# A change to a kernel

A Trainium2 kernel in Tile. Each change is traced through the code before it is run; then its result is given, and at the end why.

## The inputs

From the reference program:

~~~python
D_MODEL = 2048
BATCH = 1
SEQ = 128
DEPTH = 2
DEC_BATCH = 1
DEC_SEQ = 256
PAST_LEN = 128
GRID_W = 64
HEAD_DIM = 128
N_Q_HEADS = 8
N_KV_HEADS = 2
Q_PER_KV = N_Q_HEADS // N_KV_HEADS
ATT_WIDTH = N_Q_HEADS * HEAD_DIM
KV_WIDTH = N_KV_HEADS * HEAD_DIM
CONV_WIDTH = D_MODEL - ATT_WIDTH
CONF_WIDTH = 31
SHORT_WIDTH = 3
WINDOW = 128
Q_BLOCK = 128
ROPE_THETA = 10000.0
EPS = 1e-6
NEG_INF = -1e30
IN0 = 3 * CONV_WIDTH + 2 * ATT_WIDTH + 2 * KV_WIDTH
IN1 = 4 * CONV_WIDTH + 2 * ATT_WIDTH + 2 * KV_WIDTH
kernel_name = "hybrid_dit_prefix_context_step"
_drawn_inputs = setup_inputs
def setup_inputs(seed: int = 0) -> dict:
    key = jax.random.key(seed)
    ks = iter(jax.random.split(key, 40))
    f32 = jnp.float32
    def nrm(shape, scale):
        return jax.random.normal(next(ks), shape, f32) * scale
    def gain(n):
        return 1.0 + nrm((n,), 0.02)
    d = D_MODEL
    kv_shape = (DEC_BATCH, PAST_LEN, N_KV_HEADS, HEAD_DIM)
    return {
        "x_prompt": nrm((BATCH, SEQ, d), 1.0),
        "x_sample": nrm((DEC_BATCH, DEC_SEQ, d), 1.0),
        "cache_k0": nrm(kv_shape, 1.0),
        "cache_v0": nrm(kv_shape, 1.0),
        "cache_k1": nrm(kv_shape, 1.0),
        "cache_v1": nrm(kv_shape, 1.0),
        "c": nrm((DEC_BATCH, d), 1.0),
        "c_ctx": nrm((d,), 1.0),
        "mod_w0": nrm((d, 3 * d), 0.5 * d ** -0.5),
        "mod_b0": nrm((3 * d,), 0.01),
        "norm_g0": gain(d),
        "w_in0": nrm((d, IN0), d ** -0.5),
        "conv_w0": nrm((CONF_WIDTH, CONV_WIDTH), CONF_WIDTH ** -0.5),
        "conv_b0": nrm((CONV_WIDTH,), 0.01),
        "ln_g0": gain(CONV_WIDTH),
        "ln_b0": nrm((CONV_WIDTH,), 0.01),
        "q_norm_g0": gain(HEAD_DIM),
        "k_norm_g0": gain(HEAD_DIM),
        "w_out0": nrm((d, d), d ** -0.5),
        "mod_w1": nrm((d, 3 * d), 0.5 * d ** -0.5),
        "mod_b1": nrm((3 * d,), 0.01),
        "norm_g1": gain(d),
        "w_in1": nrm((d, IN1), d ** -0.5),
        "sink1": nrm((N_Q_HEADS,), 0.5),
        "short_w1": nrm((SHORT_WIDTH, CONV_WIDTH), SHORT_WIDTH ** -0.5),
        "w_out1": nrm((d, d), d ** -0.5),
        "final_norm_g": gain(d),
    }
def setup_inputs(seed=0):
    import zlib
    import numpy as np
    out = dict(_drawn_inputs(seed))
    spreads = {}
    factors = {'cache_k0': 8.0,
     'cache_v0': 8.0,
     'cache_k1': 8.0,
     'cache_v1': 6.589,
     'mod_b0': 4.294,
     'norm_g0': 2.989,
     'conv_b0': 8.0,
     'ln_g0': 8.0,
     'ln_b0': 26.677,
     'q_norm_g0': 8.0,
     'k_norm_g0': 2.889,
     'mod_b1': 4.314,
     'norm_g1': 2.85,
     'sink1': 64.0,
     'final_norm_g': 8.547}
    for name, (base, spread) in spreads.items():
        noise = np.random.default_rng([zlib.crc32(name.encode()), seed]).standard_normal(out[name].shape)
        drawn = base * np.exp(spread * noise) if base else spread * noise
        out[name] = __import__('jax').numpy.asarray(drawn.astype(out[name].dtype))
    for name, factor in factors.items():
        out[name] = (out[name] * factor).astype(out[name].dtype)
    return out
~~~

## The kernel

This version passes the check below. Parts that the changes do not touch are left out, as marked.

~~~python
from contextlib import ExitStack, contextmanager
import numpy as np
import concourse.bass as bass
import concourse.bacc as bacc
import concourse.tile as tile
from concourse import mybir
from concourse._compat import with_exitstack
from concourse.bass_utils import run_bass_kernel_spmd
F32 = mybir.dt.float32
F32R = mybir.dt.float32r
AF = mybir.ActivationFunctionType
ALU = mybir.AluOpType
# ... lines 13 to 16 left out
P = 128
D = 2048
KC = D // P
T = 384
TS = T + 2
NT = 3
SEQ = 128
DEC = 256
HD = 128
NH = 8
NKV = 2
CW = 1024
CONF = 31
HALF = CONF // 2
PADW = HALF + SEQ + HALF + DEC + HALF
CVW = PADW - 2 * HALF
# ... lines 33 to 39 stand in the diff
def trunk(ctx: ExitStack, tc: tile.TileContext, d: dict, o: dict):
# ... lines 41 to 47 stand in the diff
    ps_aux = ctx.enter_context(tc.tile_pool(name="ps_aux", bufs=2, space=PSUM))
    ps_gv = ctx.enter_context(tc.tile_pool(name="ps_gv", bufs=1, space=PSUM))
    def aux(name):
        return ps_aux.tile([P, 512], F32, tag="aux", name=name)
    def acc(name):
        return ps_acc.tile([P, 512], F32, tag="acc", name=name)
    ident = const.tile([P, P], F32, name="ident")
    nc.sync.dma_start(ident, d["ident"])
    def rows(tile_, at, start, name):
        src = d[name]
        if len(src.shape) == 2:
            src = src[0]
        n = src.shape[0] // P
        start(tile_[at:at + n, :], src.rearrange("(k p) -> k p", p=P))
        return at + n
    row0 = tmp.tile([96, P], F32, tag="wk", name="row0", bufs=4)
# ... lines 64 to 67 left out
    ones = const.tile([P, P], F32, name="ones")
    nc.vector.memset(ones, 1.0)
    mhalf = const.tile([P, 16], F32, name="mhalf")
    nc.vector.memset(mhalf, -0.5)
    cst = const.tile([P, KC, 32], F32, name="cst")
# ... lines 73 to 90 left out
    def side_load(dst, src):
        ins = nc.gpsimd.dma_start(dst, src).ins
        if order["hold"] is not None:
            tc.add_manual_dep(ins, order["hold"].name, SYNC, reason="side loads wait")
    def vcol(name, i):
        return vecs[name][:, i:i + 1]
    order = {"last": None, "split": None, "hold": None}
    def sync_load(dst, src):
        ins = nc.sync.dma_start(dst, src).ins
        if order["last"] is not None:
            tc.add_manual_dep(ins, order["last"].name, NOSYNC, reason="load order")
        order["last"] = ins
    def load_w(w, k0, nk, f0, nf, raw=None):
        if raw is None:
            raw = wp.tile([P, nk, nf], F32, tag="raw", name="raw")
        sync_load(raw, w[k0 * P:(k0 + nk) * P, f0:f0 + nf].rearrange("(k p) f -> p k f", p=P))
        return raw
    base = tc.cur_priority
    mods = {}
    ring = {"slots": [], "n": 0}
    def ring_slot():
        if not ring["slots"]:
            return None
        ring["n"] += 1
        return ring["slots"][ring["n"] % len(ring["slots"])]
    def gemv_block(w, f0, nf, stat, done):
        nk = 2048 // nf
        st = {}
        def unit(u):
            if u == 0:
                st["ps"] = ps_gv.tile([P, 512], F32, tag="gv", name="gv")
# ... lines 122 to 133 stand in the diff
                nc.scalar.copy(gs[:, :nf], ps[:, :nf])
                done(gs, ps)
        return [lambda u=u: unit(u) for u in range(KC // nk)]
    def mod_tile(layer, part):
        m = const.tile([P, KC, 2], F32, name=f"mod{layer}{part}")
        mods[layer, part] = m
        return m
    def mod_finish(layer, part, sl, parts):
        n = sl.stop - sl.start
        b = vecs[f"mod_b{layer}"][:, 16 * part:16 * part + 16]
        gn = vecs[f"norm_g{layer}"]
        dst = mods[layer, part][:, sl, :]
        if parts is not None:
            nc.vector.tensor_reduce(dst, parts, AX.X, ALU.add)
        bb = b[:, sl].unsqueeze(2).broadcast_to([P, n, 2])
        nc.vector.tensor_tensor(dst, dst, bb, ALU.add)
        if part == 1:
            gg = gn[:, sl].unsqueeze(2).broadcast_to([P, n, 2])
            nc.vector.scalar_tensor_tensor(dst, dst, 1.0, gg, ALU.add, ALU.mult)
    def mod_part(layer, part, widths=(512, 512, 512, 512), f0=0):
        if (layer, part) not in mods:
            mod_tile(layer, part)
        def consume(f0, nf, gs, pc):
            n = nf // P
            for i in range(n):
                nc.tensor.transpose(pc[:, i * P:(i + 1) * P], gs[:, i * P:(i + 1) * P], ident)
            sl = slice(f0 // P, (f0 + nf) // P)
            mod_finish(layer, part, sl, pc[:, :nf].rearrange("p (k g r) -> p k r g", g=4, r=32)[:, :, 0:2, :])
        units = []
        for nf in widths:
            units += gemv_block(d[f"mod_w{layer}"], part * D + f0, nf, cst,
# ... lines 165 to 182 stand in the diff
                    for g in range(2):
                        if k == 0:
                            nc.vector.tensor_scalar(av[:, g], raw[:, i], cst[:, k, g:g + 1], None, ALU.mult)
# ... lines 186 to 191 stand in the diff
                for i in range(4):
                    nc.tensor.transpose(pc[:, i * P:(i + 1) * P], av[:, g, i * P:(i + 1) * P], ident)
# ... lines 194 to 199 stand in the diff
    def bcast_cols(rs, name):
        pb = aux(name)
        for t in range(NT):
            dg = tmp.tile([P, P], F32, tag="diag", name="diag")
            nc.vector.tensor_scalar(dg, ident, rs[:, t:t + 1], None, ALU.mult)
            nc.tensor.matmul(pb[:, t * P:(t + 1) * P], lhsT=ones, rhs=dg, start=True, stop=True)
        rb = tmp.tile([P, T], F32, tag="rb", name="rb", bufs=1)
        nc.scalar.copy(rb, pb[:, :T])
        return rb
    def col_sums(av, name):
        pc = aux(name)
        for t in range(NT):
            nc.tensor.matmul(pc[:, t:t + 1], lhsT=av[:, t * P:(t + 1) * P], rhs=ones[:, :1], start=True, stop=True)
        ss = small.tile([P, NT], F32, tag="ss3", name="ss3")
        nc.vector.tensor_copy(ss, pc[:, :NT])
        return ss
    xT = big.tile([P, KC, T], F32, tag="bigA", name="xT")
    xss = const.tile([P, NT, 8], F32, name="xss")
    def x_piece(i, k0, n):
        xp = big.tile([P, NT, n * P], F32, tag="att", name="xp", bufs=3)
        sync_load(xp[:, 0, :], d["x_prompt"][0, :, k0 * P:(k0 + n) * P])
        sync_load(xp[:, 1:, :], d["x_sample"][0, :, k0 * P:(k0 + n) * P].rearrange("(t p) f -> p t f", p=P))
        for k in range(n):
            px = aux("xt_ps")
            for t in range(NT):
                nc.tensor.transpose(px[:, t * P:(t + 1) * P], xp[:, t, k * P:(k + 1) * P], ident)
            nc.vector.tensor_copy(xT[:, k0 + k, :], px[:, :T])
        for t in range(NT):
            nc.scalar.activation(xp[:, t, :], xp[:, t, :], AF.Square, accum_out=xss[:, t, i:i + 1])
    hhi = big.tile([P, KC, TS], F32R, name="hhi")
    hlo = big.tile([P, KC, TS], F32R, name="hlo")
# ... lines 231 to 247 stand in the diff
    bg = {"rate": 0.0, "due": 0.0}
    def pump():
        bg["due"] += bg["rate"]
        while bg["due"] >= 1.0 - 1e-6 and gemv_q:
            bg["due"] -= 1.0
            gemv_q.pop(0)()
    @contextmanager
# ... lines 255 to 262 left out
    def later(n):
        p = tc.cur_priority
        tc.cur_priority = p + n
        try:
            yield
        finally:
            tc.cur_priority = p + 1
# ... lines 270 to 284 stand in the diff
                    tt = slice(t * P, (t + 1) * P)
                    for n, (x, y) in enumerate(((hhi, hi), (hhi, lo), (hlo, hi))):
                        nc.tensor.matmul(pp[t], lhsT=x[:, k, tt], rhs=y[:, i, :],
                                         start=(k == k_first and n == 0), stop=(k == k_last and n == 2))
    def proj_tok(w, f0, evac, between=None, units=(0, 1, 2, 3), before=None):
        pp = [acc(f"pt{t}") for t in range(NT)]
        for u in units:
            if before:
                before(u)
            tok_unit(pp, w, u, f0, 4 * units[0], 4 * units[-1] + 3)
            if between:
                between()
            else:
                pump()
        for t in range(NT):
            evac(t, pp[t])
# ... lines 301 to 309 stand in the diff
                        fj = slice(j * P, (j + 1) * P)
                        for m, (x, y) in enumerate(((hi, hhi), (hi, hlo), (lo, hhi))):
                            nc.tensor.matmul(pp[j][:, :n], lhsT=x[:, i, fj], rhs=y[:, k, :n],
                                             start=(k == 8 * units[0] and m == 0),
                                             stop=(k == 8 * units[-1] + 7 and m == 2))
                for _ in range(FILL):
                    if fill_q:
                        fill_q.pop(0)()
# ... lines 318 to 338 stand in the diff
                rv = rope[:, 1, t, :].rearrange("p (a b c) -> p a b c", a=2, b=2)
                gv = gqk[:, i, :].rearrange("p (a b c) -> p a b c", a=2, b=2)
                ov = grope[:, i, 1, t, :].rearrange("p (a b c) -> p a b c", a=2, b=2)
                for b in range(2):
                    nc.vector.tensor_tensor(ov[:, :, b, :], rv[:, :, b, :], gv[:, :, 1 - b, :], ALU.mult)
    def rope_apply(dst, src, nh, cos, sin, w):
        cb = cos.unsqueeze(1).broadcast_to([P, nh, HD])
        sv = src.rearrange("p h (a b c) -> p h a b c", a=2, b=2)
        wv = w.rearrange("p h (a b c) -> p h a b c", a=2, b=2)
        nv = sin.rearrange("p (a b c) -> p a b c", a=2, b=2)
        for b in range(2):
            nc.vector.tensor_tensor(wv[:, :, :, b, :], sv[:, :, :, 1 - b, :],
                                    nv[:, :, b, :].unsqueeze(1).broadcast_to([P, nh, 2, 32]), ALU.mult)
        nc.vector.tensor_tensor(dst, src, cb, ALU.mult)
        nc.vector.tensor_tensor(dst, dst, w, ALU.add)
# ... lines 354 to 360 stand in the diff
        for h in range(NKV):
            nc.tensor.transpose(pk[:, h * P:(h + 1) * P], kc[:, h * HD:(h + 1) * HD], ident)
        nc.scalar.copy(kT[:, :, P:2 * P], pk[:, :2 * P].rearrange("p (h c) -> p h c", h=2))
        return kT, v
    def nat_tiles():
        return [big.tile([P, NH + NKV, HD], F32, tag="att", name=f"nat{t}", bufs=3) for t in range(NT)]
    KCOL = (0, 2 * P, 3 * P)
    VSLOT = (0, 2, 3)
    def qkv_tile(layer, t, kT, v, nat, mix, base):
# ... lines 370 to 376 stand in the diff
            nc.vector.tensor_reduce(ss, sq, AX.X, ALU.add)
            rs = small.tile([P, NH + NKV], F32, tag="rs", name="rs")
            rstd_from(rs, ss, NH + NKV, HD)
            nc.vector.tensor_tensor(x, x, rs.unsqueeze(2).broadcast_to([P, NH + NKV, HD]), ALU.mult)
            for i, h0, h1 in ((1, NH, NH + NKV), (0, 0, NH)):
                xx = x[:, h0:h1, :]
                if t == 0:
                    nc.vector.tensor_tensor(xx, xx, gqk[:, i, :].unsqueeze(1).broadcast_to([P, h1 - h0, HD]), ALU.mult)
                else:
                    rope_apply(xx, xx, h1 - h0, grope[:, i, 0, t - 1, :], grope[:, i, 1, t - 1, :], rw[:, h0:h1, :])
        elif t > 0:
            rope_apply(x, x, NH + NKV, rope[:, 0, t - 1, :], rope[:, 1, t - 1, :], rw)
        if t == 0:
            side_load(o[f"new_k{layer}"].rearrange("b s h d -> (b s) h d"), x[:, NH:, :])
            side_load(o[f"new_v{layer}"].rearrange("b s h d -> (b s) (h d)"), v[:, 0, :])
        pk = aux("kT_ps")
        for h in range(NKV):
            nc.tensor.transpose(pk[:, h * P:(h + 1) * P], x[:, NH + h, :], ident)
        nc.scalar.copy(kT[:, :, KCOL[t]:KCOL[t] + P], pk[:, :2 * P].rearrange("p (h c) -> p h c", h=2))
        for q in range(2):
            pq = aux("qT_ps")
            for i in range(4):
                nc.tensor.transpose(pq[:, i * P:(i + 1) * P], x[:, 4 * q + i, :], ident)
            nc.scalar.activation(mix[:, base + 4 * q:base + 4 * q + 4, t * P:(t + 1) * P],
                                 pq.rearrange("p (h c) -> p h c", h=4), AF.Copy, scale=float(HD) ** -0.5)
    def attend(layer, t, kv, kT, v, mix, base):
        nk = 1 if t == 0 else 3
        c0 = 0 if t == 0 else P
        slots = (0,) if t == 0 else (1, 2, 3)
        h0 = base + 4 * kv
        nm = small.tile([P, 4], F32, tag="nm", name="nm")
        den = small.tile([P, 4], F32, tag="den", name="den")
        pr = big.tile([P, 4, 3 * P], F32, tag="att", name="pr", bufs=3)
        for h in range(4):
            ps = aux("s_ps")[:, :nk * P]
            nc.tensor.matmul(ps, lhsT=mix[:, h0 + h, t * P:(t + 1) * P], rhs=kT[:, kv, c0:c0 + nk * P],
# ... lines 413 to 419 stand in the diff
            nc.scalar.activation(pr[:, h, :nk * P], ps, AF.Exp, bias=nm[:, h:h + 1], accum_out=den[:, h:h + 1])
        if layer == 1:
            se = small.tile([P, 4], F32, tag="se", name="se")
            nc.vector.tensor_tensor(se, nm, sink[:, 4 * kv:4 * kv + 4], ALU.add)
            nc.scalar.activation(se, se, AF.Exp)
            nc.vector.tensor_tensor(den, den, se, ALU.add)
        nc.vector.reciprocal(den, den)
        for h in range(4):
            nc.scalar.activation(pr[:, h, :nk * P], pr[:, h, :nk * P], AF.Copy, scale=den[:, h:h + 1])
        pT = big.tile([P, 3, 512], F32, tag="att", name="pT", bufs=3)
        for j in range(nk):
# ... lines 431 to 435 left out
        for j in range(nk):
            nc.tensor.matmul(po, lhsT=v[:, slots[j], kv * HD:(kv + 1) * HD], rhs=pT[:, j, :],
                             start=(j == 0), stop=(j == nk - 1))
        nc.scalar.copy(mix[:, h0:h0 + 4, t * P:(t + 1) * P], po.rearrange("p (h c) -> p h c", h=4))
    def qkv_evacs(v, nat, rs=None):
        def put(dst, ps, t):
            if rs is None:
                nc.scalar.copy(dst, ps)
            else:
                nc.scalar.activation(dst, ps, AF.Copy, scale=rs[:, t:t + 1])
# ... lines 446 to 456 left out
        for g, c0, c1 in GROUPS:
            nc.scalar.activation(out[:, c0:c1], ps[:, c0:c1], func, bias=b[:, g:g + 1])
    def gate_mul(mix, base, bias=False):
        def ev(c):
            def go(j, ps):
# ... lines 462 to 467 left out
                nc.vector.tensor_tensor(m, m, sg, ALU.mult)
            return go
        return ev
    def out_proj(layer, w, mix, units, each=None):
        gate = mods[layer, 2]
        for u in units:
            for k in range(8 * u, 8 * u + 8):
                split(hhi[:, k, :T], hlo[:, k, :T], mix[:, k, :])
        for fb in range(8):
            def ev(j, ps, fb=fb):
                f = 2 * fb + j
                for g, c0, c1 in GROUPS:
                    nc.vector.scalar_tensor_tensor(xT[:, f, c0:c1], ps[:, c0:c1], gate[:, f, g:g + 1], xT[:, f, c0:c1],
                                                   ALU.mult, ALU.add)
                if each:
                    each(f)
            proj_feat(w, 256 * fb, ev, units)
    def square_sum():
        av = tmp.tile([P, T], F32, tag="sacc", name="sacc", bufs=1)
        def each(f):
            if f == 0:
                nc.scalar.activation(av, xT[:, f, :], AF.Square)
            else:
                s = tmp.tile([P, T], F32, tag="wk", bufs=4, name="sqf")
                nc.scalar.activation(s, xT[:, f, :], AF.Square)
                nc.gpsimd.tensor_tensor(av, av, s, ALU.add)
        return av, each
    w0 = d["w_in0"]
# ... lines 496 to 512 stand in the diff
    k0 = 0
    for j, nf in enumerate(widths):
        n = nf // P
        with first():
            x_piece(j, k0, n)
            for _ in range(2048 // (2048 // nf * P)):
# ... lines 519 to 525 stand in the diff
            order["hold"] = order["split"]
    load_vectors()
    load_tables()
    ss0 = small.tile([P, NT], F32, tag="ss3", name="ss0")
    nc.vector.tensor_reduce(ss0, xss[:, :, :len(widths)], AX.X, ALU.add)
    rs0 = const.tile([P, NT], F32, name="rs0")
    rstd_from(rs0, ss0, NT, D)
    rb0 = bcast_cols(rs0, "rb0")
    kT, v = qkv_state(0)
    nat = nat_tiles()
    eq0, eq1, ekv = qkv_evacs(v, nat, rs0)
    for t in range(NT):
        eq0(t, pq[0][t])
        eq1(t, pq[1][t])
    cw = const.tile([P, 8, 34], F32, name="cw")
    for h in range(4):
        crow = tmp.tile([34, 256], F32, tag="cv", name="crow", bufs=2)
        side_load(crow[:31, :], d["conv_w0"][:, 256 * h:256 * h + 256])
        side_load(crow[31:34, :], d["short_w1"][:, 256 * h:256 * h + 256])
# ... lines 545 to 548 left out
    order["hold"] = None
    shift_q = mod_part(0, 0)
    lead = [6, 5, 5, 0]
    def some_shifts():
        with first():
            for _ in range(lead.pop(0)):
                shift_q.pop(0)()
# ... lines 556 to 565 stand in the diff
        for g, ts in ((0, (0,)), (1, (1, 2))):
            nc.tensor.matmul(pb, lhsT=selb[:, g, :], rhs=gs, start=True, stop=True)
            for t in ts:
                if b < 2:
                    x = nat[t][:, 4 * b:4 * b + 4, :]
                    nc.vector.tensor_tensor(x, x, pb.rearrange("p (h c) -> p h c", h=4), ALU.add)
                else:
                    x = nat[t][:, NH:, :]
                    nc.vector.tensor_tensor(x, x, pb[:, :256].rearrange("p (h c) -> p h c", h=2), ALU.add)
                    x = v[:, VSLOT[t], :]
                    nc.vector.tensor_tensor(x, x, pb[:, 256:], ALU.add)
    bias_q = [f for b in range(3) for f in gemv_block(w0, 3072 + 512 * b, 512, sst, lambda gs, ps, b=b: add_bias(b, gs, ps))]
    apad = big.tile([P, 8, PADW], F32, tag="apad", name="apad")
    nc.gpsimd.memset(apad, 0.0)
    def attention0():
        for t in range(NT):
            qkv_tile(0, t, kT, v, nat, mix, 8)
        for t in range(NT):
            for kv in range(NKV):
                attend(0, t, kv, kT, v, mix, 8)
    def conv_steps(c):
        st = {}
        def tap(j):
            if j == 0:
                st["o"] = tmp.tile([P, CVW], F32, tag="cv", name="cv", bufs=2)
                nc.vector.tensor_scalar(st["o"], apad[:, c, 0:CVW], cw[:, c, 0:1], vcol("conv_b0", c), ALU.mult, ALU.add)
            else:
                nc.vector.scalar_tensor_tensor(st["o"], apad[:, c, j:j + CVW], cw[:, c, j:j + 1], st["o"], ALU.mult, ALU.add)
        def done():
            nc.scalar.copy(apad[:, c, 0:SEQ], st["o"][:, 0:SEQ])
# ... lines 596 to 602 stand in the diff
            sg = tmp.tile([P, T], F32, tag="wk", bufs=4, name="sgb")
            biased(sg, ps, AF.Sigmoid, shift_bias(ps))
            sgs.append(sg)
        def ev_ga(j, ps, sgs=sgs, fb=fb):
            c = 2 * fb + j
            b = shift_bias(ps)
            for g, c0, c1 in GROUPS:
                p0 = HALF if g == 0 else HALF + S0
                nc.vector.scalar_tensor_tensor(apad[:, c, p0:p0 + c1 - c0], ps[:, c0:c1], b[:, g:g + 1], sgs[j][:, c0:c1],
                                               ALU.add, ALU.mult)
            with later(LATER):
                for f in conv_steps(c):
                    f()
        proj_feat(w0, 1024 + 256 * fb, ev_gb, n=TS)
# ... lines 617 to 624 stand in the diff
        for c in range(2, 8):
            nc.gpsimd.tensor_tensor(av, av, apad[:, c, :T], ALU.add)
        pm = aux("mean")
        nc.tensor.matmul(pm[:, :T], lhsT=ones, rhs=av, start=True, stop=True)
        ln["m"] = tmp.tile([P, T], F32, tag="rb", name="mean", bufs=1)
        nc.scalar.activation(ln["m"], pm[:, :T], AF.Copy, scale=1.0 / CW)
    def ln_center(c):
        nc.vector.tensor_tensor(apad[:, c, :T], apad[:, c, :T], ln["m"], ALU.subtract)
        if c == 0:
            ln["v"] = tmp.tile([P, T], F32, tag="sacc", name="lvar", bufs=1)
            nc.scalar.activation(ln["v"], apad[:, c, :T], AF.Square)
        else:
            s = tmp.tile([P, T], F32, tag="wk", bufs=4, name="sql")
            nc.scalar.activation(s, apad[:, c, :T], AF.Square)
            nc.gpsimd.tensor_tensor(ln["v"], ln["v"], s, ALU.add)
    def ln_rstd():
        ss = col_sums(ln["v"], "lnv")
        rs = small.tile([P, NT], F32, tag="rs3", name="rsl")
        rstd_from(rs, ss, NT, CW)
        ln["r"] = bcast_cols(rs, "rbl")
# ... lines 645 to 650 stand in the diff
    ln_rstd()
    for c in range(8):
        ln_out(c)
    for fb in range(4):
        def ev_a(j, ps, fb=fb):
            biased(mix[:, 2 * fb + j, :], ps, AF.Silu, shift_bias(ps))
# ... lines 657 to 670 stand in the diff
    drain(gemv_q)
    for k in range(8):
        make_h(1, k)
    split(hhi[:, :, T:], hlo[:, :, T:], mods[1, 0])
    ss1 = col_sums(av, "ss1")
    rs1 = small.tile([P, NT], F32, tag="rs3", name="rs1")
    rstd_from(rs1, ss1, NT, D)
    rb1 = bcast_cols(rs1, "rb1")
    mix = big.tile([P, KC, T], F32, tag="bigB", name="mix1")
    w1 = d["w_in1"]
    kT, v = qkv_state(1)
    epad = big.tile([P, 8, PADW], F32, tag="apad", name="epad")
    nc.gpsimd.memset(epad, 0.0)
    def short_conv(c):
        e = epad[:, c, :]
        b = HALF - 1
        cv = tmp.tile([P, CVW], F32, tag="cv", name="cv1", bufs=2)
        nc.vector.tensor_scalar(cv, e[:, b:b + CVW], cw[:, c, 31:32], None, ALU.mult)
        nc.vector.scalar_tensor_tensor(cv, e[:, b + 1:b + 1 + CVW], cw[:, c, 32:33], cv, ALU.mult, ALU.add)
        for g, c0, c1 in GROUPS:
            f0 = 0 if g == 0 else S0
            nc.vector.scalar_tensor_tensor(mix[:, 8 + c, c0:c1], e[:, b + 2 + f0:b + 2 + f0 + c1 - c0], cw[:, c, 33:34],
                                           cv[:, f0:f0 + c1 - c0], ALU.mult, ALU.add)
    def scale_x(dst, k):
        for g, c0, c1 in GROUPS:
            ins = nc.vector.scalar_tensor_tensor(dst[:, c0:c1], xT[:, k, c0:c1], mods[1, 1][:, k, g:g + 1], rb1[:, c0:c1],
                                                 ALU.mult, ALU.mult).ins
            tc.add_manual_dep(ins, order["split"].name, NOSYNC, reason="weights first")
    def shift_split(src, k):
        for g, c0, c1 in GROUPS:
# ... lines 701 to 704 left out
    def conv_pair(fb, free):
        dcs = []
        def ev_dc(j, ps):
            s = tmp.tile([P, T], F32, tag="wk", bufs=4, name="dcs")
            if free:
                b = shift_bias(ps)
                nc.vector.tensor_tensor(s, ps[:, :T], rb1, ALU.mult)
# ... lines 712 to 715 left out
        def ev_dx(j, ps):
            c = 2 * fb + j
            if free:
                b = shift_bias(ps)
                x = tmp.tile([P, T], F32, tag="wk", bufs=4, name="dxs")
                nc.vector.tensor_tensor(x, ps[:, :T], rb1, ALU.mult)
            for g, c0, c1 in GROUPS:
                p0 = HALF if g == 0 else HALF + S0
                e = epad[:, c, p0:p0 + c1 - c0]
                if free:
                    nc.vector.scalar_tensor_tensor(e, x[:, c0:c1], b[:, g:g + 1], dcs[j][:, c0:c1], ALU.add, ALU.mult)
                else:
                    nc.vector.tensor_tensor(e, ps[:, c0:c1], dcs[j][:, c0:c1], ALU.mult)
            short_conv(c)
        kw = dict(units=(1, 0), n=TS) if free else {}
        proj_feat(w1, 3584 + 256 * fb, ev_dc, **kw)
        proj_feat(w1, 4608 + 256 * fb, ev_dx, **kw)
    spare = [big.tile([P, 2, T], F32, tag="att", name="spare", bufs=3) for _ in range(2)]
    order1 = (*range(8, KC), *range(8))
    scaled = {k: spare[k // 2 - 4][:, k % 2, :] if 8 <= k < 12 else mix[:, k, :] for k in order1}
    conv_pair(0, True)
    fill_q.extend((lambda k=k: scale_x(scaled[k], k)) for k in order1)
    conv_pair(1, True)
    nat = nat_tiles()
    eq0, eq1, ekv = qkv_evacs(v, nat)
    late = (2, 3, 0, 1)
    proj_tok(w1, 0, eq0, units=late,
# ... lines 743 to 748 stand in the diff
        for kv in range(NKV):
# ... lines 750 to 756 stand in the diff
            nc.vector.tensor_tensor(m, ps[:, :T], m, ALU.mult)
        return go
    for fb in range(4):
        proj_feat(w1, 2560 + 256 * fb, ev_db(2 * fb))
# ... lines 761 to 769 stand in the diff
    side_load(frow, d["final_norm_g"].rearrange("(k p) -> k p", p=P))
    pg = aux("gfT")
    nc.tensor.transpose(pg[:, :KC], frow, ident[:KC, :KC])
    nc.vector.tensor_copy(gf, pg[:, :KC])
    av, square = square_sum()
    tail = []
    def y_block(q, t, new=aux):
        py = new("y_ps")
        for i in range(4):
            nc.tensor.transpose(py[:, i * P:(i + 1) * P], xT[:, 4 * q + i, t * P:(t + 1) * P], ident)
        return py
    def each(f):
        if not y:
            y.append(big.tile([P, NT, D], F32, tag="bigB", name="y"))
        if f < KC - 2:
            square(f)
        else:
            tail.append(tmp.tile([P, T], F32, tag="wk", bufs=4, name="sqf"))
            nc.scalar.activation(tail[-1], xT[:, f, :], AF.Square)
        nc.vector.tensor_scalar(xT[:, f, :], xT[:, f, :], gf[:, f:f + 1], None, ALU.mult)
# ... lines 790 to 796 stand in the diff
    for n, x in enumerate(tail):
        for t in range(NT):
            nc.tensor.matmul(pc[:, t:t + 1], lhsT=x[:, t * P:(t + 1) * P], rhs=ones[:, :1], start=(n == 0 and t == 0),
                             stop=(n == 2 and t == NT - 1))
    rs2 = small.tile([P, NT], F32, tag="rs3", name="rs2")
    nc.vector.tensor_scalar(rs2, pc[:, :NT], 1.0 / D, EPS, ALU.mult, ALU.add)
    nc.gpsimd.tensor_tensor(rs2, rs2, mhalf[:, :NT], ALU.pow)
    y = y[0]
    def finish(t, c0, c1, src, act):
        dst = o["y_prompt"][0] if t == 0 else o["y_sample"][0, (t - 1) * P:t * P, :]
        if act:
            nc.scalar.activation(y[:, t, c0:c1], src, AF.Copy, scale=rs2[:, t:t + 1])
        else:
            nc.vector.tensor_scalar(y[:, t, c0:c1], src, rs2[:, t:t + 1], None, ALU.mult)
        nc.sync.dma_start(dst[:, c0:c1], y[:, t, c0:c1])
    finish(0, 0, 512, y[:, 0, 0:512], False)
    finish(0, 512, 1536, y[:, 0, 512:1536], False)
    finish(0, 1536, D, y_block(3, 0), True)
    for t in range(1, NT):
# ... lines 816 to 818 left out
_INS = ["x_prompt", "x_sample", "cache_k0", "cache_v0", "cache_k1", "cache_v1", "c", "c_ctx",
        "mod_w0", "mod_b0", "norm_g0", "w_in0", "conv_w0", "conv_b0", "ln_g0", "ln_b0",
        "q_norm_g0", "k_norm_g0", "w_out0", "mod_w1", "mod_b1", "norm_g1", "w_in1", "sink1",
        "short_w1", "w_out1", "final_norm_g"]
_OUTS = [("y_prompt", (1, SEQ, D)), ("y_sample", (1, DEC, D)),
         ("new_k0", (1, SEQ, NKV, HD)), ("new_v0", (1, SEQ, NKV, HD)),
         ("new_k1", (1, SEQ, NKV, HD)), ("new_v1", (1, SEQ, NKV, HD))]
def _tables():
# ... lines 827 to 837 left out
    tri = np.stack([np.where(j <= i, 0.0, -1e30), np.where(j >= i, 0.0, -1e30)], axis=1).astype(f)
# ... lines 839 to 842 left out
    selb = np.repeat(sel[:, :, None], P, axis=2)
# ... lines 844 to 853 left out
    for name, shape in _OUTS:
# ... lines 855 to 859 left out
~~~

## The check

Each version is built for the chip and then run in the instruction-level simulator with its race detector on. The run must end, and the outputs must be finite and agree with the reference within bounds. A version can fail by a data race, a semaphore race, a deadlock, NaN or inf, wrong values, a read of memory that it has not written, or a refusal by the build. The simulator fills memory that was never written with NaN and refuses most reads of bytes that still belong to an earlier tile. Tile gives a tile its slot at its first write; tiles of one tag take their slots in the order in which the code first writes them, while other ready work may be reordered; a deadlock over slots is found when the kernel is built.

## Change 1, to the kernel above

~~~diff
--- before.py
+++ after.py
@@ -33,7 +33,12 @@
 S0 = SEQ + HALF
 EPS = 1e-6
 LATER = 4000
+NRAW = 6
+NHI = 3
+NLO = 3
 FILL = 3
+RA = 1.5
+RB = 1.1
 GRID_W = 64
 GROUPS = ((0, 0, SEQ), (1, SEQ, T))
 @with_exitstack
@@ -41,7 +46,7 @@
     nc = tc.nc
     const = ctx.enter_context(tc.tile_pool(name="const", bufs=1))
     big = ctx.enter_context(tc.tile_pool(name="big", bufs=1))
-    wp = ctx.enter_context(tc.tile_pool(name="wp", bufs=3))
+    wp = ctx.enter_context(tc.tile_pool(name="wp", bufs=NRAW))
     tmp = ctx.enter_context(tc.tile_pool(name="tmp", bufs=2))
     small = ctx.enter_context(tc.tile_pool(name="small", bufs=2))
     ps_acc = ctx.enter_context(tc.tile_pool(name="ps_acc", bufs=5, space=PSUM))
@@ -122,12 +127,14 @@
             ps = st["ps"]
             slot = ring_slot()
             if slot is not None:
-                slot = slot.rearrange("p (k f) -> p k f", f=nf)
-            raw = load_w(w, nk * u, nk, f0, nf, slot)
+                raws = [load_w(w, nk * u, nk, f0, nf, slot.rearrange("p (k f) -> p k f", f=nf))]
+            else:
+                raws = [load_w(w, nk * u + nk // 2 * i, nk // 2, f0, nf) for i in range(2)]
             for i in range(nk):
                 g = i % 4
                 k = nk * u + i
-                nc.tensor.matmul(ps[32 * g:32 * g + 32, :nf], lhsT=stat[:, k, :], rhs=raw[:, i, :],
+                raw = raws[i * len(raws) // nk]
+                nc.tensor.matmul(ps[32 * g:32 * g + 32, :nf], lhsT=stat[:, k, :], rhs=raw[:, i % raw.shape[1], :],
                                  start=(k < 4), stop=(k >= KC - 4))
             if nk * (u + 1) == KC:
                 gs = tmp.tile([P, 512], F32, tag="gs", name="gs", bufs=1)
@@ -165,18 +172,15 @@
                                 lambda gs, ps, f0=f0, nf=nf: consume(f0, nf, gs, ps))
             f0 += nf
         return units
-    def mod_vector(layer, part, blocks):
+    def mod_vector(layer, part, j, av, ring):
         if (layer, part) not in mods:
             mod_tile(layer, part)
         w = d[f"mod_w{layer}"]
-        gt = big.tile([P, 8 * PADW], F32, tag="apad", name="gt")
-        av = gt[:, :1024].rearrange("p (g f) -> p g f", g=2)
-        for j in blocks:
-            f0 = part * D + 512 * j
+        f0 = part * D + 512 * j
+        av = av.rearrange("p (g f) -> p g f", g=2)
+        with later(LATER):
             for u in range(8):
-              with later(LATER):
-                o0 = 1024 * (1 + (8 * j + u) % 2)
-                raw = gt[:, o0:o0 + 1024].rearrange("p (k f) -> p k f", k=2)
+                raw = ring[u % len(ring)].rearrange("p (k f) -> p k f", k=2)
                 side_load(raw, w[2 * u * P:(2 * u + 2) * P, f0:f0 + 512].rearrange("(k p) f -> p k f", p=P))
                 for i in range(2):
                     k = 2 * u + i
@@ -186,6 +190,7 @@
                         else:
                             nc.vector.scalar_tensor_tensor(av[:, g], raw[:, i], cst[:, k, g:g + 1], av[:, g],
                                                            ALU.mult, ALU.add)
+        def done():
             sl = slice(4 * j, 4 * j + 4)
             for g in range(2):
                 pc = ps_gv.tile([P, 512], F32, tag="gv", name="gvt")
@@ -194,6 +199,7 @@
                 nc.vector.tensor_reduce(mods[layer, part][:, sl, g:g + 1], pc.rearrange("p (k c) -> p k c", k=4),
                                         AX.X, ALU.add)
             mod_finish(layer, part, sl, None)
+        return done
     def rstd_from(dst, src, n, mean):
         nc.gpsimd.tensor_scalar(dst, src, 1.0 / mean, EPS, ALU.mult, ALU.add)
         nc.gpsimd.tensor_tensor(dst, dst, mhalf[:, :n], ALU.pow)
@@ -231,17 +237,17 @@
     def split(dst_hi, dst_lo, src):
         nc.scalar.copy(dst_hi, src)
         order["split"] = nc.vector.tensor_tensor(dst_lo, src, dst_hi.bitcast(F32), ALU.subtract).ins
-    def make_h(layer, k, rb=None, shift=False):
-        a, s = mods[layer, 1], mods[layer, 0] if shift else None
+    def make_h(layer, k):
+        for g, c0, c1 in GROUPS:
+            a = mods[layer, 1][:, k, g:g + 1]
+            nc.scalar.activation(hhi[:, k, c0:c1], xT[:, k, c0:c1], AF.Copy, scale=a)
+            nc.vector.scalar_tensor_tensor(hlo[:, k, c0:c1], xT[:, k, c0:c1], a, hhi[:, k, c0:c1].bitcast(F32),
+                                           ALU.mult, ALU.subtract)
+    def make_normed(k, rb):
         h = tmp.tile([P, T], F32, tag="wk", bufs=4, name="h32")
         for g, c0, c1 in GROUPS:
-            if rb is None:
-                nc.vector.tensor_scalar(h[:, c0:c1], xT[:, k, c0:c1], a[:, k, g:g + 1], None, ALU.mult)
-            else:
-                nc.vector.scalar_tensor_tensor(h[:, c0:c1], xT[:, k, c0:c1], a[:, k, g:g + 1], rb[:, c0:c1],
-                                               ALU.mult, ALU.mult)
-            if shift:
-                nc.vector.tensor_scalar(h[:, c0:c1], h[:, c0:c1], s[:, k, g:g + 1], None, ALU.add)
+            nc.vector.scalar_tensor_tensor(h[:, c0:c1], xT[:, k, c0:c1], mods[0, 1][:, k, g:g + 1], rb[:, c0:c1],
+                                           ALU.mult, ALU.mult)
         split(hhi[:, k, :T], hlo[:, k, :T], h)
     gemv_q = []
     fill_q = []
@@ -270,15 +276,15 @@
     def drain(lst):
         while lst:
             lst.pop(0)()
-    def wsplit(raw_half, nk, nf):
-        hi = wp.tile([P, nk, nf], F32R, tag="whi", name="whi", bufs=2)
-        lo = wp.tile([P, nk, nf], F32R, tag="wlo", name="wlo", bufs=2)
-        split(hi, lo, raw_half)
+    def load_split(w, k0, nk, f0, nf):
+        raw = load_w(w, k0, nk, f0, nf)
+        hi = wp.tile([P, nk, nf], F32R, tag="whi", name="whi", bufs=NHI)
+        lo = wp.tile([P, nk, nf], F32R, tag="wlo", name="wlo", bufs=NLO)
+        split(hi, lo, raw)
         return hi, lo
     def tok_unit(pp, w, u, f0, k_first=0, k_last=KC - 1):
-        raw = load_w(w, 4 * u, 4, f0, 512)
         for hf in range(2):
-            hi, lo = wsplit(raw[:, 2 * hf:2 * hf + 2, :], 2, 512)
+            hi, lo = load_split(w, 4 * u + 2 * hf, 2, f0, 512)
             for i in range(2):
                 k = 4 * u + 2 * hf + i
                 for t in range(NT):
@@ -301,9 +307,8 @@
     def proj_feat(w, f0, evac, units=(0, 1), n=T):
         pp = [acc(f"pf{j}") for j in range(2)]
         for u in units:
-            raw = load_w(w, 8 * u, 8, f0, 256)
             for hf in range(2):
-                hi, lo = wsplit(raw[:, 4 * hf:4 * hf + 4, :], 4, 256)
+                hi, lo = load_split(w, 8 * u + 4 * hf, 4, f0, 256)
                 for i in range(4):
                     k = 8 * u + 4 * hf + i
                     for j in range(2):
@@ -318,21 +323,20 @@
             pump()
         for j in range(2):
             evac(j, pp[j])
-    selb = const.tile([P, 2, P], F32, name="selb")
     rope = const.tile([P, 2, 2, HD], F32, name="rope")
-    tri = const.tile([P, 2, P], F32, name="tri")
-    gqk = const.tile([P, 2, HD], F32, name="gqk")
     nsink = const.tile([P, NH], F32, name="nsink")
     sink = const.tile([P, NH], F32, name="sink")
-    grope = const.tile([P, 2, 2, 2, HD], F32, name="grope")
+    tables = {}
     def load_tables():
-        side_load(selb, d["selb"])
         side_load(rope, d["rope"])
-        side_load(tri, d["tri"])
+        side_load(sink, d["sink1"].rearrange("(a f) -> a f", a=1).broadcast_to([P, NH]))
+        nc.vector.tensor_scalar(nsink, sink, -1.0, None, ALU.mult)
+    def gain_tables(room):
+        grope = room[:, 2048:3072].rearrange("p (i s t c) -> p i s t c", i=2, s=2, t=2)
+        gqk = room[:, 1792:2048].rearrange("p (i c) -> p i c", i=2)
+        tables["q"] = (gqk, grope)
         for i, nm in enumerate(("q_norm_g0", "k_norm_g0")):
             side_load(gqk[:, i, :], d[nm].rearrange("(a f) -> a f", a=1).broadcast_to([P, HD]))
-        side_load(sink, d["sink1"].rearrange("(a f) -> a f", a=1).broadcast_to([P, NH]))
-        nc.vector.tensor_scalar(nsink, sink, -1.0, None, ALU.mult)
         for i in range(2):
             for t in range(2):
                 nc.vector.tensor_tensor(grope[:, i, 0, t, :], rope[:, 0, t, :], gqk[:, i, :], ALU.mult)
@@ -354,7 +358,7 @@
     def qkv_state(layer):
         kT = big.tile([P, NKV, 512], F32, tag="kT", name="kT")
         v = big.tile([P, 4, NKV * HD], F32, tag="v", name="v")
-        kc = tmp.tile([P, NKV * HD], F32, tag="kc", name="kc", bufs=1)
+        kc = tmp.tile([P, NKV * HD], F32, tag="cv", name="kc", bufs=2)
         side_load(kc, d[f"cache_k{layer}"].rearrange("b s h d -> (b s) (h d)"))
         side_load(v[:, 1, :], d[f"cache_v{layer}"].rearrange("b s h d -> (b s) (h d)"))
         pk = aux("kcT")
@@ -370,7 +374,9 @@
         x = nat[t]
         scratch = mix[:, 8 - base:16 - base, :].rearrange("p c t -> p (c t)")
         sq = scratch[:, 0:1280].rearrange("p (h c) -> p h c", c=HD)
-        rw = scratch[:, 1792:3072].rearrange("p (h c) -> p h c", c=HD)
+        w0 = 1792 if layer else 0
+        rw = scratch[:, w0:w0 + 1280].rearrange("p (h c) -> p h c", c=HD)
+        gqk, grope = tables["q"]
         if layer == 0:
             nc.scalar.activation(sq, x, AF.Square)
             ss = small.tile([P, NH + NKV], F32, tag="ss", name="ss")
@@ -413,7 +419,7 @@
                              start=True, stop=True)
             if layer == 1 and t > 0:
                 sl = slice(2 * P, 3 * P) if t == 1 else slice(P, 2 * P)
-                nc.vector.tensor_tensor(ps[:, sl], ps[:, sl], tri[:, t - 1, :], ALU.add)
+                nc.vector.tensor_tensor(ps[:, sl], ps[:, sl], tables["tri"][:, t - 1, :], ALU.add)
             nc.vector.tensor_reduce(nm[:, h:h + 1], ps, AX.X, ALU.max, negate=True)
             if layer == 1:
                 nc.vector.tensor_tensor(nm[:, h:h + 1], nm[:, h:h + 1], nsink[:, 4 * kv + h:4 * kv + h + 1], ALU.min)
@@ -496,17 +502,14 @@
     ring_a = big.tile([P, 3, 2048], F32, tag="bigB", name="ring")
     ring_b = big.tile([P, 8 * PADW], F32, tag="apad", name="ring2")
     ring["slots"] = [ring_a[:, 0], ring_a[:, 1], ring_a[:, 2], ring_b[:, :2048]]
-    def q_unit(k0):
-        raw = load_w(w0, k0, 2, 3072, 1024)
-        for i in range(2):
-            k = k0 + i
-            hi, lo = wsplit(raw[:, i:i + 1, :], 1, 1024)
-            for b in range(2):
-                for t in range(NT):
-                    tt = slice(t * P, (t + 1) * P)
-                    for n, (x, y) in enumerate(((hhi, hi), (hhi, lo), (hlo, hi))):
-                        nc.tensor.matmul(pq[b][t], lhsT=x[:, k, tt], rhs=y[:, 0, 512 * b:512 * b + 512],
-                                         start=(k == 0 and n == 0), stop=(k == KC - 1 and n == 2))
+    def q_unit(k):
+        hi, lo = load_split(w0, k, 1, 3072, 1024)
+        for b in range(2):
+            for t in range(NT):
+                tt = slice(t * P, (t + 1) * P)
+                for n, (x, y) in enumerate(((hhi, hi), (hhi, lo), (hlo, hi))):
+                    nc.tensor.matmul(pq[b][t], lhsT=x[:, k, tt], rhs=y[:, 0, 512 * b:512 * b + 512],
+                                     start=(k == 0 and n == 0), stop=(k == KC - 1 and n == 2))
     widths = (256, 256, 512, 512, 512)
     scale_q = mod_part(0, 1, widths)
     pq = [[acc("q0") for t in range(NT)], [acc("q1"), acc("q1"), aux("q1")]]
@@ -519,7 +522,7 @@
                 scale_q.pop(0)()
             for k in range(k0, k0 + n):
                 make_h(0, k)
-        for k in range(k0, k0 + n, 2):
+        for k in range(k0, k0 + n):
             q_unit(k)
         k0 += n
         if j == 1:
@@ -556,10 +559,14 @@
     proj_tok(w0, 4096, ekv, between=some_shifts)
     ring["slots"] = []
     for k in range(KC):
-        make_h(0, k, rb0)
+        make_normed(k, rb0)
     mix = big.tile([P, KC, T], F32, tag="bigB", name="mix0")
     split(hhi[:, :, T:], hlo[:, :, T:], mods[0, 0])
-    sst = mix[:, 3:5, :].rearrange("p c t -> p (c t)")[:, 128:640].rearrange("p (k c) -> p k c", c=32)
+    spare = mix[:, :8, :].rearrange("p c t -> p (c t)")
+    gain_tables(spare)
+    selb = spare[:, :256].rearrange("p (g c) -> p g c", g=2)
+    side_load(selb, d["selb"])
+    sst = spare[:, 1280:1792].rearrange("p (k c) -> p k c", c=32)
     nc.gpsimd.memset(sst, 0.0)
     nc.gpsimd.tensor_copy(sst[:, :, 0:2], mods[0, 0])
     def add_bias(b, gs, pb):
@@ -596,7 +603,7 @@
             nc.scalar.copy(apad[:, c, SEQ:T], st["o"][:, S0:S0 + DEC])
         return [lambda j=j: tap(j) for j in range(CONF)] + [done]
     bg["rate"] = 2.0
-    gemv_q.extend(bias_q + mod_part(0, 2) + mod_part(1, 1) + mod_part(1, 0, (512, 512, 512)))
+    gemv_q.extend(bias_q + mod_part(0, 2) + mod_part(1, 1) + mod_part(1, 0, (512,)))
     for fb in range(4):
         sgs = []
         def ev_gb(j, ps, sgs=sgs):
@@ -617,8 +624,13 @@
         proj_feat(w0, 256 * fb, ev_ga, n=TS)
         if fb == 1:
             attention0()
-            bg["rate"] = 1.1
+            bg["rate"] = RA
+    def area(tag, n):
+        return big.tile([P, {"apad": 8 * PADW, "att": 1280}.get(tag, 1024)], F32, tag=tag, name="area", bufs=n)
     ln = {}
+    vring = [area("att", 3)[:, :1024] for _ in range(2)]
+    sums = [area(tag, n) for tag, n in (("kT", 1), ("v", 1), ("att", 3))]
+    shifts = [mod_vector(1, 0, j, sums[j - 1][:, :1024], vring) for j in (1, 2, 3)]
     def ln_mean():
         av = tmp.tile([P, T], F32, tag="sacc", name="lsum", bufs=1)
         nc.gpsimd.tensor_tensor(av, apad[:, 0, :T], apad[:, 1, :T], ALU.add)
@@ -645,6 +657,7 @@
     def ln_out(c):
         nc.vector.tensor_tensor(apad[:, c, :T], apad[:, c, :T], ln["r"], ALU.mult)
         nc.scalar.activation(apad[:, c, :T], apad[:, c, :T], AF.Silu, scale=vcol("ln_g0", c), bias=vcol("ln_b0", c))
+    bg["rate"] = RB
     ln_mean()
     for c in range(8):
         ln_center(c)
@@ -657,14 +670,15 @@
         proj_feat(w0, 2048 + 256 * fb, ev_a, n=TS)
     evb = gate_mul(mix, 8, bias=True)
     for fb in range(4):
-        proj_feat(w0, 4608 + 256 * fb, evb(2 * fb), n=TS)
+        proj_feat(w0, 4608 + 256 * fb, evb(2 * fb), (1, 0), TS)
     for c in range(8):
         nc.vector.tensor_tensor(mix[:, c, :], mix[:, c, :], apad[:, c, :T], ALU.mult)
-    mod_vector(1, 0, (3,))
     out_proj(0, d["w_out0"], mix, (1,))
     av, square = square_sum()
     def each(f):
         square(f)
+        if f in (3, 5, 7) and shifts:
+            shifts.pop(0)()
         if f >= 8:
             make_h(1, f)
     out_proj(0, d["w_out0"], mix, (0,), each)
@@ -743,6 +757,9 @@
              before=lambda u: [shift_split(scaled[k], k) for k in range(4 * u, 4 * u + 4)])
     proj_tok(w1, 512, eq1, units=late)
     proj_tok(w1, 1024, ekv, units=late)
+    tri = mix[:, 8:16, :].rearrange("p c t -> p (c t)")[:, 1536:1792].rearrange("p (t c) -> p t c", t=2)
+    side_load(tri, d["tri"])
+    tables["tri"] = tri
     for t in range(NT):
         qkv_tile(1, t, kT, v, nat, mix, 0)
     for t in range(NT):
@@ -750,7 +767,9 @@
             attend(1, t, kv, kT, v, mix, 0)
     for fb in range(2, 4):
         conv_pair(fb, False)
-    mod_vector(1, 2, (0, 1, 2, 3))
+    vring = [area(tag, n)[:, :1024] for tag, n in (("att", 3), ("apad", 1))]
+    sums = [area(tag, n) for tag, n in (("kT", 1), ("v", 1), ("att", 3), ("att", 3))]
+    gates = [mod_vector(1, 2, j, sums[j][:, :1024], vring) for j in range(4)]
     def ev_db(c):
         def go(j, ps):
             m = mix[:, 8 + c + j, :]
@@ -761,9 +780,11 @@
     evd = gate_mul(mix, 8)
     for fb in range(4):
         proj_feat(w1, 5632 + 256 * fb, evd(2 * fb))
+    for done in gates:
+        done()
     evc = gate_mul(mix, 0)
     for fb in range(4):
-        proj_feat(w1, 1536 + 256 * fb, evc(2 * fb))
+        proj_feat(w1, 1536 + 256 * fb, evc(2 * fb), (1, 0))
     y = []
     gf = const.tile([P, KC], F32, name="gf")
     frow = tmp.tile([KC, P], F32, tag="diag", name="frow")
@@ -790,7 +811,7 @@
         if f % 4 == 1 and f > 4:
             q = f // 4 - 1
             nc.scalar.copy(y[0][:, 0, 512 * q:512 * q + 512], y_block(q, 0))
-    out_proj(1, d["w_out1"], mix, (0, 1), each)
+    out_proj(1, d["w_out1"], mix, (1, 0), each)
     mid = [y_block(q, 1, acc) for q in range(3)]
     pc = aux("ss2")
     tail.insert(0, av)
~~~

### Trace

1. Hunks in order.
- Constants: NRAW=6, NHI=3, NLO=3, RA, RB. Pool `wp` gets bufs=NRAW.
- `gemv_block`: two half-size `raw` tiles when no ring slot is given.
- `mod_vector`: one block `j`, caller-supplied `av` and `ring`, load and multiply work under `later(LATER)`, returns `done`, which uses PSUM tag `gv`.
- `make_h`: ACT writes `hhi`, DVE writes `hlo`. New `make_normed`.
- `wsplit` becomes `load_split`, in `tok_unit`, `proj_feat` and `q_unit`.
- `selb`, `tri`, `gqk`, `grope` leave `const` for regions of `mix`. `kc` moves to tag `cv`. `rw` starts at 0 in layer 0.
- `mod_part(1, 0, (512,))`; areas in tags `att`, `kT`, `v`, `apad`; `units` order (1, 0) in three places.

2. Space in `wp`. Old `raw` was [4,512] floats = 8192 B × 3 = 24576 B. Now every raw is 1024 floats ([2,512], [4,256], [1,1024]), so 4096 × 6 = 24576 B. `whi` and `wlo` go from 2 to 3 slots of 4096 B each: +8192 B. Removed: `selb` 1024, `tri` 1024, `gqk` 1024, `grope` 4096, `kc` 1024 = 8192 B. The net change is 0 B. Areas fit: `att` 1280 against 1536 floats of `pr`, `kT` and `v` 1024 against 1024, `apad` 3432 against 3432.

3. `gemv_block`, nf=512: nk=4. i=0,1 give `raws[0]` and i=2,3 give `raws[1]` (2·2//4=1), with `i % 2` = 0,1,0,1. The second load starts at k chunk nk·u+2. For nf=256: nk=8, halves of 4, i=7 → raws[1], index 3. With a ring slot the list has length 1, `i//nk`=0 and `i % nk`=i. Column group g = k mod 4 still, so the start and stop flags still hit each quadrant once.

4. `q_unit(k)` loads one chunk [1,1024] and uses `y[:, 0, ...]`. start at k=0, stop at k=15. The loop now steps by 1, so all 16 chunks are covered. `order["split"]` is set inside `load_split`, so `order["hold"] = order["split"]` at j=1 finds an instruction although `make_h` no longer sets it.

5. `make_h`: hi = rounded (x·a) and lo = x·a − hi. ACT Copy takes a [P,1] scale, an operand form the Trainium skill allows in "ScalarE: Activation LUTs". DVE reads two SBUF tensors, both starting at partition 0. The bitcast read of `hhi` follows its write in code, so the dependency is tracked. Each call at k≥8 in `each` writes `hhi[:, f]` while `out_proj(0, ..., (0,), each)` reads only k 0..7. Chunks 8..15 were last read by the (1,) pass, and that WAR is tracked.

6. `mix0` layout, `spare` = 3072 floats: `selb` 0:256, `sst` 1280:1792 (16·32=512), `gqk` 1792:2048, `grope` 2048:3072. They are disjoint. Layer 0 `qkv_tile` has base 8, so scratch is the same 8 chunks: `sq` 0:1280 and `rw` 0:1280. Do `sq` and `rw` clash? `sq` is consumed by `tensor_reduce(ss, sq...)` before `rope_apply` writes `rw`. Does `sq` kill `selb`? `bias_q` has 3·4=12 units. Before `attention0` at fb=1 there are 4 `proj_feat` calls × 2 pumps × 2.0 = 16 pops, so all selb reads precede it. `ev_a` writes mix chunks 0..7 only after attention, when the gain tables are dead. Layer 1 unpacks `tables["q"]` but never reads those views, since both uses with gains are under `layer == 0`.

7. Who fills `grope` before its read? `gain_tables` loads `gqk` and multiplies with `rope`, loaded by `load_tables` earlier. The first mix write must wait for `ring_a` in tag bigB; `ring["slots"] = []` stands before it, and the shift units have been popped (6+5+5=16), so no later ring access remains.

8. `mix1`: `tri` is flat 1536:1792 of chunks 8..15, chunk 12. Chunk 12 held `scaled[12]`, read by `shift_split` in the first `proj_tok`, before the `tri` load. `rw` is at 1792:3072 in layer 1, and `sq` is not used. conv_pair(0) and (1) write chunks 8..11 = 0:1536. conv_pair(2), which overwrites chunk 12, comes after every `attend`. `tables["tri"]` is set before `attend(1, ...)`. The host `tri` is stacked on axis=1, giving the [P,2,P] expected.

9. PSUM tag `gv` has one slot: can `done` fall inside an open gemv group? Units: 12 + 16 + 16 + 4 = 48. Pops: 16 by fb=1, then 8 pumps × 1.5 = 12 → 28. Next, 16 pumps × 1.1 = 17.6 → 45, and out_proj's (1,) pass has 8 pumps × 1.1, reaching 48 within three. At `each(3)` the queue is empty, so no group is open. `mods[0,2]` ends at unit 28, before out_proj(0); `mods[1,1]` ends at 44, before `make_h(1, 8)`.

10. Coverage of `mods[1,0]`: block 0 by `mod_part`, blocks 1,2,3 by `shifts` with `sums[j-1]`. f runs 0..15, so f=3,5,7 pop all three before `split(..., mods[1, 0])`. `mods[1,2]`: four gates, all `done()` before out_proj(1).

11. Slots for areas. Shifts: `att` takes vring 2 + sums[2] = 3 of 3. `attention0` is over and the next `att` tile is `spare`, after `done`. `kT` and `v` are next taken by `qkv_state(1)`, after `done`. First writes in code order: ring[0], ring[1], then sums[2]; no earlier one waits on a later one. Gates: `att` ring + sums[2] + sums[3] = 3, and `apad` ring after the last `short_conv` read of `epad`. The `done` functions read `av` only, and no load waits on PE work behind them. `ring[u % 2]` reuse is write-after-read on one tile, tracked.

12. `kc` in `cv` (2 slots, 399 floats against 256): layer 0 kc precedes the four `crow`; layer 1 kc follows all conv steps, which do not depend on it. No cycle.

13. Order (1, 0): start at k=8·1 and stop at 8·0+7=7, the last chunk visited. `(1, 0)` lands in the `units` parameter and TS in `n`. In out_proj(1) both halves are split before any projection, and `y` in bigB is first written after those splits.

14. Lines inside `gate_mul` are left out; nothing printed makes them touch the moved tables. The riskiest new access is `selb` sharing 0:256 with `sq`, closed by `bg["rate"] = 2.0` giving 16 pops against 12 needed. The next riskiest is tag `gv`, closed by the count of 48. No fault was found, so the forecast is that the version passes.

Verdict before the run: it passes the check (chance of passing: 85 in 100).

### Result

The version passed the check.

## Why change 1 passed

A near version produced NaN or inf:

~~~text
NonfiniteError: s_ps_7337 has 2976 nan elements, 18.1640625%
~~~

From that version to this one:

~~~diff
--- before.py
+++ after.py
@@ -671,5 +671,5 @@
     evb = gate_mul(mix, 8, bias=True)
     for fb in range(4):
-        proj_feat(w0, 4608 + 256 * fb, evb(2 * fb), n=TS)
+        proj_feat(w0, 4608 + 256 * fb, evb(2 * fb), (1, 0), TS)
     for c in range(8):
         nc.vector.tensor_tensor(mix[:, c, :], mix[:, c, :], apad[:, c, :T], ALU.mult)
@@ -751,7 +751,4 @@
     fill_q.extend((lambda k=k: scale_x(scaled[k], k)) for k in order1)
     conv_pair(1, True)
-    tri = mix[:, 8:16, :].rearrange("p c t -> p (c t)")[:, 1536:1792].rearrange("p (t c) -> p t c", t=2)
-    side_load(tri, d["tri"])
-    tables["tri"] = tri
     nat = nat_tiles()
     eq0, eq1, ekv = qkv_evacs(v, nat)
@@ -761,4 +758,7 @@
     proj_tok(w1, 512, eq1, units=late)
     proj_tok(w1, 1024, ekv, units=late)
+    tri = mix[:, 8:16, :].rearrange("p c t -> p (c t)")[:, 1536:1792].rearrange("p (t c) -> p t c", t=2)
+    side_load(tri, d["tri"])
+    tables["tri"] = tri
     for t in range(NT):
         qkv_tile(1, t, kT, v, nat, mix, 0)
@@ -785,5 +785,5 @@
     evc = gate_mul(mix, 0)
     for fb in range(4):
-        proj_feat(w1, 1536 + 256 * fb, evc(2 * fb))
+        proj_feat(w1, 1536 + 256 * fb, evc(2 * fb), (1, 0))
     y = []
     gf = const.tile([P, KC], F32, name="gf")
~~~

The easiest place to break is `tri`, now a view of `mix`. Flat 1536:1792 of chunks 8 to 15 is columns 0 to 255 of chunk 12, which is also `scaled[12]`. `conv_pair(1, True)` makes 2 `proj_feat` calls × 4 halves × `FILL = 3` = 24 pops, so all 16 `scale_x` calls stand before it ends. The first `proj_tok` reads chunk 12 through `shift_split(scaled[k], k)`. The passing version writes `side_load(tri, d["tri"])` after all three `proj_tok` calls, and the next writer of those columns, `conv_pair(2, False)`, follows every `attend`; `rw` in layer 1 starts at 1792, just past them.

The near version put that load between `conv_pair(1, True)` and the first `proj_tok`. Tile tracks the dependencies between accesses to one tile, so overlapping ones follow the order written: the mask replaced `scaled[12]` before it was read, without any race.

Its 0 and -1e30 values likely went through `shift_split` into `hhi` and `hlo`, then into q and k, whose product overflows fp32. The message fits: 2976 / 16384 is 18.1640625%, so the read of `s_ps` covers [128, 128]: either the `t == 0` case, to which `attend` never adds the mask, or `ps[:, sl]` for `t > 0`, read before the mask is added. The NaN therefore came in through q or k. The two `(1, 0)` edits only reorder a sum over chunks.

On a chip. No chip run of this version is shown, and a pass in the simulator leaves that open.

The trace in hindsight. Step 8 decided it: chunk 12 "held `scaled[12]`, read by `shift_split` in the first `proj_tok`, before the `tri` load". That is exactly the line order in which the near version differs. Recounts agree: 8192 B added and removed in step 2, 16 pops against 12 units in step 6, and 16 + 12 + 17 = 45 of 48 units in step 9, with the last 3 popped in three pumps. Step 14 ranked `selb` and tag `gv` as riskiest and left out `tri`, the place the near run shows breaking. Step 14 rests in part on left-out helpers, and step 8 on `shift_split`, whose body is only partly printed. The pass settles those doubts for the simulator.

To carry over. When a constant table moves into a region of a reused tile, list every value already parked in those bytes and check that the table's load stands after the last read of each, and the table's own last read before the next writer. Tile keeps the written order of overlapping accesses to one tile, even where that order destroys live data.
